# A change to a kernel

A Trainium2 kernel in Tile. Each change is traced through the code before it is run; then its result is given, and at the end why.

## The inputs

From the reference program:

~~~python
D_MODEL = 1024
BATCH = 1
SEQ = 256
DEPTH = 2
GRID_W = 64
CTX_LEN = 256
HEAD_DIM = 64
A_HEADS = 4
A_VDIM = 2 * HEAD_DIM
A_WIDTH = A_HEADS * A_VDIM
B_HEADS = 8
B_KV_HEADS = 2
B_REP = B_HEADS // B_KV_HEADS
B_WIDTH = B_HEADS * HEAD_DIM
A_Q_COLS = A_HEADS * 2 * HEAD_DIM
A_K_COLS = A_HEADS * 2 * HEAD_DIM
A_V_COLS = A_WIDTH
B_Q_COLS = B_HEADS * HEAD_DIM
B_K_COLS = B_KV_HEADS * HEAD_DIM
B_V_COLS = B_KV_HEADS * HEAD_DIM
IN_COLS = A_Q_COLS + A_K_COLS + A_V_COLS + B_Q_COLS + B_K_COLS + B_V_COLS
IN_SPLITS = (A_Q_COLS,
             A_Q_COLS + A_K_COLS,
             A_Q_COLS + A_K_COLS + A_V_COLS,
             A_Q_COLS + A_K_COLS + A_V_COLS + B_Q_COLS,
             A_Q_COLS + A_K_COLS + A_V_COLS + B_Q_COLS + B_K_COLS)
MIX_WIDTH = A_WIDTH + B_WIDTH
CONV_WIDTH = 3
MLP_HIDDEN = 4 * D_MODEL
ROPE_THETA = 10000.0
ROPE_FREQS = HEAD_DIM // 4
Q_BLOCK = 128
N_EVEN = (DEPTH + 1) // 2
N_ODD = DEPTH // 2
N_MOD = 6
EPS = 1e-6
DEPTH_2 = 1
def setup_inputs(seed=0):
    out = dict(first_inputs(seed))
    for name, value in second_inputs(seed + 1).items():
        if name != "x":
            out[name + "_2"] = value
    return out
def setup_inputs(seed=0):
    import zlib
    import numpy as np
    out = dict(_drawn_inputs(seed))
    spreads = {}
    factors = {'diff_lambda': 8.0,
     'diff_subln_g': 8.0,
     'q_norm_g': 8.0,
     'k_norm_g': 8.0,
     'conv_b': 8.0,
     'moba_q_gain_2': 5.832,
     'moba_k_gain_2': 4.59,
     'ffn_norm_g_2': 8.0,
     'peer_w_q_2': 3.982,
     'peer_sub_keys_2': 3.956,
     'peer_u_2': 4.364,
     'peer_v_2': 3.966}
    for name, (base, spread) in spreads.items():
        noise = np.random.default_rng([zlib.crc32(name.encode()), seed]).standard_normal(out[name].shape)
        drawn = base * np.exp(spread * noise) if base else spread * noise
        out[name] = __import__('jax').numpy.asarray(drawn.astype(out[name].dtype))
    for name, factor in factors.items():
        out[name] = (out[name] * factor).astype(out[name].dtype)
    return out
~~~

## The kernel

This version passes the check below. Parts that the changes do not touch are left out, as marked.

~~~python
import math
from contextlib import ExitStack, contextmanager
import numpy as np
import concourse.bass as bass
import concourse.tile as tile
from concourse import mybir
F32 = mybir.dt.float32
F32R = mybir.dt.float32r
BF16 = mybir.dt.bfloat16
I32 = mybir.dt.int32
U32 = mybir.dt.uint32
AF = mybir.ActivationFunctionType
OP = mybir.AluOpType
AX = mybir.AxisListType
PSUM = bass.MemoryType.PSUM
DRAM = bass.MemoryType.DRAM
D = 1024
KD = 8
S = 256
NT = 2
HID = 4096
ALPHA = float(4 ** 0.25)
EPS = 1e-6
NEG = -1e30
GRID_W = 64
LAM_INIT = 0.8 - 0.6 * math.exp(0.0)
RECT = ((0, 1, 16), (1, 2, 8), (2, 4, 5), (4, 8, 3), (8, 16, 1))
NCAND = sum((b - a) * w for a, b, w in RECT)
TL = 384
CD = 448
VG = D - CD
AHEAD = 6
LEAD = 10
NV = (2, 2)
FROM = 132
HOT, LAG = 8, 4
ROWS = 7
ORDERED = tuple(getattr(mybir.EngineType, e) for e in ("Activation", "DVE", "PE", "Pool"))
ENG0 = ("vs", "ss")
ENG1 = ("vs", "vv")
def shape_constants():
    f = np.float32
    t = np.arange(S)
    inv = (f(10000.0) ** (-np.arange(16, dtype=f) / f(16))).astype(f)
    ang = np.stack([t // GRID_W, t % GRID_W], -1).astype(f)[:, :, None] * inv
    c, s = np.cos(ang).astype(f), np.sin(ang).astype(f)
    rope_c = np.stack([c, c], 2).reshape(S, 64)
    rope_s = np.stack([-s, s], 2).reshape(S, 64)
    inv = (f(10000.0) ** (-np.arange(32, dtype=f) / f(32))).astype(f)
    ang = t.astype(f)[:, None] * inv[None]
    c, s = np.cos(ang).astype(f), np.sin(ang).astype(f)
    rot_c = np.concatenate([c, c], 1)
    rot_s = np.concatenate([-s, s], 1)
    tabs = np.stack([rope_c, rope_s, rot_c, rot_s], 1).reshape(2, 128, 4, 64)
    lg = np.log1p(-np.exp2(-5.0 - np.arange(8)))
    i = np.arange(128)
    rel = i[None, :] - i[:, None]
    tt = np.arange(S)[:, None]
    dec = np.stack([np.exp(tt * lg), 0.125 * np.exp(-tt * lg)], 1).reshape(2, 128, 2, 8).astype(f)
    causal = (rel >= 0).astype(f)
    m = np.arange(TL)
    dist = 255 - m
    n = np.maximum(dist, 0)
    nf = np.maximum(n, 1).astype(f)
    large = 16 + (np.log(nf / f(16)).astype(f) / f(math.log(2048 / 16)) * f(16)).astype(np.int32)
    buck = np.where(n < 16, n, np.minimum(large, 31))
    oh = np.zeros((33, TL), f)
    oh[buck, m] = 1.0
    oh[:, dist < 0] = 0.0
    oh[32, dist < 0] = 1.0
    ident = np.eye(128, dtype=f)
    iota = np.broadcast_to(np.arange(128, dtype=f), (128, 128)).copy()
    sel = np.zeros((4, 32, 2), f)
    sel[:, 0, 0] = sel[:, 1, 1] = 1.0
    return {"k_sel": sel.reshape(128, 2), "k_tabs": np.ascontiguousarray(tabs.astype(f)), "k_dec": dec, "k_causal": causal, "k_oh": oh, "k_ident": ident,
            "k_iota": iota}
class Net:
    def __init__(self, tc, ins, out, dbg):
        self.tc, self.nc, self.i, self.out, self.dbg = tc, tc.nc, ins, out, dbg
        self.bg = []
        self.n, self.pace, self.credit = 0, 1.0, 0.0
        self.rows, self.mod, self.gate = {}, {}, {}
    def name(self, p):
        self.n += 1
        return f"{p}{self.n}"
    def dump(self, key, ap):
        if self.dbg and key in self.dbg:
            self.nc.sync.dma_start(self.dbg[key], ap)
    def tick(self):
        self.credit += self.pace
        while self.credit >= 1.0:
            self.credit -= 1.0
            if self.bg and next(self.bg[0], 0) is None:
                self.bg.pop(0)
    def finish(self, g):
        for _ in g:
            pass
        if g in self.bg:
            self.bg.remove(g)
    def mm3(self, ps, a, b, ak, bk, start, stop):
        nc = self.nc
        nc.tensor.matmul(ps, ak(a[0]), bk(b[0]), start=start, stop=False, skip_group_check=True)
        nc.tensor.matmul(ps, ak(a[0]), bk(b[1]), start=False, stop=False, skip_group_check=True)
        self.last = nc.tensor.matmul(ps, ak(a[1]), bk(b[0]), start=False, stop=stop, skip_group_check=True)
    def slab(self, src, k0, c0, w=512, pool=None, aside=False):
        nc = self.nc
        self.tick()
        raw = self.raw.tile([128, 2, 512], F32, name="raw")
        nc.sync.dma_start(raw[:, :, :w], src[k0 * 128:(k0 + 2) * 128, c0:c0 + w].rearrange("(k p) n -> p k n", p=128))
        pool = pool or self.wsp
        hi = pool.tile([128, 2, 512], F32R, name="whi")
        lo = pool.tile([128, 2, 512], F32R, name="wlo")
        nc.scalar.activation(hi[:, :, :w], raw[:, :, :w], AF.Copy)
        (nc.gpsimd if aside else nc.vector).tensor_tensor(lo[:, :, :w], raw[:, :, :w], hi[:, :, :w].bitcast(F32),
                                                          op=OP.subtract)
        return hi, lo
    def split(self, full, hi, lo):
        self.nc.scalar.activation(hi, full, AF.Copy)
        return self.nc.vector.tensor_tensor(lo, full, hi.bitcast(F32), op=OP.subtract)
    def acc(self):
        return self.ps.tile([128, 512], F32, name="acc", bufs=4)
    def wk(self):
        return self.ps.tile([128, 512], F32, name="wk", bufs=4)
    def rsqrt(self, x, n):
        nc = self.nc
        p = self.sm
        t = p.tile([128, 16], I32, name="rs_i")
        y = p.tile([128, 16], F32, name="rs_y", bufs=8)
        z = p.tile([128, 16], F32, name="rs_z")
        nc.vector.tensor_scalar(t[:, :n], x.bitcast(I32), 1, None, op0=OP.arith_shift_right)
        nc.vector.tensor_scalar(y[:, :n].bitcast(I32), t[:, :n], -1.0, float(0x5f3759df), op0=OP.mult, op1=OP.add)
        for _ in range(3):
            nc.vector.tensor_tensor(z[:, :n], y[:, :n], y[:, :n], op=OP.mult)
            nc.vector.scalar_tensor_tensor(z[:, :n], z[:, :n], -0.5, x, op0=OP.mult, op1=OP.mult)
            nc.vector.scalar_tensor_tensor(y[:, :n], z[:, :n], 1.5, y[:, :n], op0=OP.add, op1=OP.mult)
        return y[:, :n]
    def rsqrt_of_sum(self, ss):
        nc = self.nc
        v = self.sm.tile([128, 1], F32, name="rv_v")
        nc.vector.tensor_scalar(v, ss, 1.0 / D, EPS, op0=OP.mult, op1=OP.add)
        y = self.sm.tile([128, 1], F32, name="rv_y")
        z = self.sm.tile([128, 1], F32, name="rv_z")
        q = self.sm.tile([128, 1], F32, name="rv_q")
        nc.scalar.activation(q, ss, AF.Sqrt, bias=self.eps, scale=1.0 / D)
        nc.vector.reciprocal(y, q)
        nc.vector.tensor_tensor(z, y, y, op=OP.mult)
        nc.vector.scalar_tensor_tensor(z, z, -0.5, v, op0=OP.mult, op1=OP.mult)
        o = self.sm.tile([128, 1], F32, name="rv_o", bufs=6)
        nc.vector.scalar_tensor_tensor(o, z, 1.5, y, op0=OP.add, op1=OP.mult)
        return o
    def rms(self, src):
        nc = self.nc
        j = self.wd.tile([128, D], BF16, name="junk", bufs=1)
        ss = self.sm.tile([128, 1], F32, name="rms_s")
        nc.scalar.activation(j, src, AF.Square, accum_out=ss)
        return self.rsqrt_of_sum(ss)
    def transpose_in(self, src, t, hT, A=None, B=None, kd=KD):
        nc = self.nc
        sl = slice(t * 128, (t + 1) * 128)
        for g in range(kd // 4):
            ks = slice(g * 4, g * 4 + 4)
            pair = isinstance(hT, tuple)
            full = self.wd.tile([128, 4, 128], F32, name="full", bufs=3) if pair else hT[:, ks, sl]
            p = self.wk()
            for k in range(4):
                nc.tensor.transpose(p[:, k * 128:(k + 1) * 128], src[:, (g * 4 + k) * 128:(g * 4 + k + 1) * 128],
                                    self.ident)
            if A is None:
                nc.vector.tensor_copy(full, p.rearrange("p (k n) -> p k n", k=4))
            else:
                for k in range(4):
                    kk = g * 4 + k
                    pk = p[:, k * 128:(k + 1) * 128]
                    if k % 2:
                        nc.scalar.activation(full[:, k, :], pk, AF.Identity, scale=A[:, kk:kk + 1],
                                             bias=0.0 if B is None else B[:, kk:kk + 1])
                    elif B is None:
                        ins = nc.vector.tensor_scalar(full[:, k, :], pk, A[:, kk:kk + 1], None, op0=OP.mult)
                    else:
                        nc.vector.tensor_scalar(full[:, k, :], pk, A[:, kk:kk + 1], B[:, kk:kk + 1],
                                                op0=OP.mult, op1=OP.add)
            if pair:
                ins = self.split(full, hT[0][:, ks, sl], hT[1][:, ks, sl])
        return ins
    def hT(self):
        return tuple(self.hp.tile([128, KD, S], F32R, name="hT", bufs=4) for _ in range(2))
    def x8(self, shape, dt=F32):
        return self.xp.tile(shape, dt, name="x8", bufs=3)
    def bcast(self, src, off, n=D, name="gb", pool=None, bufs=2):
        g = (pool or self.wd).tile([128, n], F32, name=name, bufs=bufs)
        self.nc.gpsimd.dma_start(g, bass.AP(tensor=src.tensor, offset=src.offset + off, ap=[[0, 128], [1, n]]))
        return g
    def lin_T(self, src, c0, n, acts, k=KD, skew=(), last=None, aside=()):
        for c in range(0, n, 512):
            w = min(512, n - c)
            slabs = {}
            for p0 in range(0, len(acts), 2):
                pair = acts[p0:p0 + 2]
                ps = [self.acc() for _ in pair]
                for k0 in range(0, k, 2):
                    if k0 not in slabs:
                        slabs[k0] = self.slab(src, k0, c0 + c, w, last if c + 512 >= n else None, c // 512 in aside)
                order = [(k0, x) for k0 in range(0, k, 2) for x in range(len(pair))]
                if c // 512 in skew:
                    order.sort(key=lambda o: o[1])
                for k0, x in order:
                    h, t = pair[x]
                    s = slice(t * 128, (t + 1) * 128)
                    for m in range(2):
# ... lines 210 to 214 left out
    def lin_F(self, hT, src, c0, first=False):
        if first:
            for (h, t), c, ps in self.lin_T(src, c0, 512, [(hT, 0), (hT, 1)], skew=(0,), aside=(0,)):
                o = self.wd.tile([128, 512], F32, name="mr", bufs=2)
# ... lines 219 to 235 left out
    def ada(self, l, g):
# ... lines 237 to 239 left out
        b = self.adp.tile([128, 512], F32, name="adab", bufs=1)
# ... lines 241 to 248 left out
        for n in range(2 * KD + 1):
            if n < 2 * KD:
                k, f = divmod(n, 2)
                raw[n] = self.adp.tile([128, 1024], F32, name="adaw", bufs=2)
# ... lines 253 to 263 left out
        rows = self.adp.tile([128, 512], F32, name="adar", bufs=2)
# ... lines 265 to 267 left out
        if g:
            gt = self.dr.tile([D], F32, name=f"gate{l}{g}")
# ... lines 270 to 274 left out
    def ada_fm(self, rows, name):
        nc = self.nc
        p = self.wk()
        for c in range(4):
            nc.tensor.transpose(p[:, c * 128:(c + 1) * 128], rows[:, c * 128:(c + 1) * 128], self.ident)
        t = self.cp.tile([128, 2, 16], F32, name=name)
        pv = p.rearrange("p (c j m) -> p m j c", c=4, j=4)
        for m in range(2):
            nc.vector.tensor_copy(t[:, m, :].rearrange("p (j c) -> p j c", j=4), pv[:, m, :, :])
        return t
    def add_norm(self, t, ps, gate):
        nc = self.nc
        r = self.wd.tile([128, D], F32, name="resid", bufs=2)
        sm = self.sm.tile([128, 2], F32, name="ln_s")
# ... lines 289 to 293 left out
        nm = self.sm.tile([128, 1], F32, name="ln_m")
        nc.vector.scalar_tensor_tensor(nm, sm[:, 0:1], sm[:, 1:2], self.rD, op0=OP.add, op1=OP.mult)
        j = self.wd.tile([128, D], BF16, name="junk", bufs=1)
        ss = self.sm.tile([128, 1], F32, name="ln_q")
        nc.scalar.activation(j, r, AF.Square, bias=nm, accum_out=ss)
        rs = self.rsqrt_of_sum(ss)
        nc.vector.tensor_scalar(r, r, nm, rs, op0=OP.add, op1=OP.mult)
        return r
    def affine_x(self, t, r, g, b):
        nc = self.nc
        nc.vector.tensor_tensor(self.X[:, t, :], r, g, op=OP.mult)
        nc.vector.tensor_tensor(self.X[:, t, :], self.X[:, t, :], b, op=OP.add)
    def affine_fm(self, gcol, bcol, sc, sh, name):
        nc = self.nc
        A = self.cp.tile([128, 8], F32, name=name + "A")
        B = self.cp.tile([128, 8], F32, name=name + "B")
        nc.vector.scalar_tensor_tensor(A, sc, 1.0, gcol, op0=OP.add, op1=OP.mult)
        nc.vector.scalar_tensor_tensor(B, sc, 1.0, bcol, op0=OP.add, op1=OP.mult)
        nc.vector.tensor_tensor(B, B, sh, op=OP.add)
        return A, B
    def mlp(self, l, hT, done, vectors):
# ... lines 315 to 317 left out
        def up(j):
            hid = self.x8([128, 2, 4, S], F32R)
            hids[j] = (hid[:, 0], hid[:, 1])
            for bs, ts, ps in self.lin_F(hT, w1, j * 512, first=(j == 0)):
                r = self.wd.tile([128, 512], F32, name="mr", bufs=2).rearrange("p (n t) -> p n t", n=ps.shape[1])
                nc.scalar.activation(r, ps, AF.Relu)
                nc.vector.tensor_tensor(r, r, r, op=OP.mult)
                self.split(r, hids[j][0][:, bs, ts], hids[j][1][:, bs, ts])
# ... lines 326 to 344 left out
        with self.tc.tile_pool(name=f"wx{l}", bufs=4, reuse_waits="tile") as wx:
# ... lines 346 to 352 left out
def staggered(n, first, second, lag):
    held = {}
    for k in range(n + lag):
        if k < n:
            held[k] = first(k)
        if k >= lag:
            second(k - lag, held.pop(k - lag))
def rope_apply(net, z, nh, cosT, sinT, dst, halfview, rstd=None):
    nc = net.nc
    n = nh * 64
    t1 = net.wa.tile([128, 512], F32, name="rp1", bufs=1)
    t2 = net.wa.tile([128, 512], F32, name="rp2", bufs=1)
# ... lines 365 to 383 left out
def head_rms(net, z, nh, scale=None):
    nc = net.nc
    n = nh * 64
    j = net.wa.tile([128, 512], F32, name="rp1", bufs=1)
    nc.scalar.activation(j[:, :n], z, AF.Square, scale=1.0 if scale is None else scale)
    ss = net.sm.tile([128, 8], F32, name="hss")
    nc.vector.tensor_reduce(ss[:, :nh], j[:, :n].rearrange("p (h d) -> p h d", h=nh), axis=AX.X, op=OP.add)
    nc.vector.tensor_scalar(ss[:, :nh], ss[:, :nh], 1.0 / 64, EPS, op0=OP.mult, op1=OP.add)
    r = net.rsqrt(ss[:, :nh], nh)
    if scale is not None:
        nc.vector.tensor_scalar(r, r, scale, None, op0=OP.mult)
    return r
def trans4(net, src, dst, n=4):
    nc = net.nc
    p = net.wk()
    for k in range(n):
        nc.tensor.transpose(p[:, k * 128:(k + 1) * 128], src[:, k * 128:(k + 1) * 128], net.ident)
    nc.scalar.activation(dst, p[:, :n * 128].rearrange("p (k t) -> p k t", k=n), AF.Copy)
def softmax_rows(net, sc, e):
    nc = net.nc
    m = net.sm.tile([128, 1], F32, name="smx")
    nc.vector.tensor_reduce(m, sc, axis=AX.X, op=OP.max, negate=True)
    ss = net.sm.tile([128, 1], F32, name="sms")
    nc.scalar.activation(e, sc, AF.Exp, bias=m, accum_out=ss)
    r = net.sm.tile([128, 1], F32, name="smr")
    nc.vector.reciprocal(r, ss)
    return r
def start(net, hL, hC):
    nc, tc, i = net.nc, net.tc, net.i
    w = i["attn_w_in"][0]
    m00 = net.cp.tile([128, 2, KD, 2], F32, name="m00")
    acts = [(hC, 0), (hC, 1), (hL, 0), (hL, 1)]
    ps = [net.acc() for _ in acts]
    with tc.tile_pool(name="start", bufs=1, reuse_waits="tile") as st:
        bias = st.tile([128, 2, KD], F32, name="bias")
        nc.sync.dma_start(bias, i["k_b00"])
        sel = st.tile([128, 2], F32, name="sel")
# ... lines 421 to 423 left out
        def modulation(k):
            a = st.tile([128, KD, 2, 128], F32, name="a00", bufs=3)
# ... lines 426 to 435 left out
            r = st.tile([128, 2, 128], F32, name="r00", bufs=2)
# ... lines 437 to 446 left out
        def products(k, _):
            for j, (h, t) in enumerate(acts):
                s = slice(t * 128, (t + 1) * 128)
                net.mm3(ps[j], h, sl[k], lambda q: q[:, k, s], lambda b: b[:, k % 2, :], k == 0, k == KD - 1)
        staggered(KD, modulation, products, 1)
    return list(zip(acts, ps))
def first_attention(net, hL, hC, kps):
    nc, tc, i = net.nc, net.tc, net.i
    w = i["attn_w_in"][0]
    with tc.tile_pool(name="at", bufs=1, reuse_waits="tile") as ap:
        net.wa = ap
        qA = net.wd.tile([128, 4, S], F32, name="gb", bufs=2)
        kA = net.x8([128, 4, 512])
        qB = net.wd.tile([128, 4, S], F32, name="gb", bufs=2)
        kB = ap.tile([128, 2, 512], F32, name="kB")
        vA = net.x8([128, 4, 512])
        vB = ap.tile([128, 4, 128], F32, name="vB")
# ... lines 464 to 467 left out
        lv = ap.tile([128, 4, 64], F32, name="lv")
        nc.gpsimd.dma_start(lv, bass.AP(tensor=i["diff_lambda"].tensor, offset=i["diff_lambda"].offset,
                                        ap=[[0, 128], [64, 4], [1, 64]]))
        lj = ap.tile([128, 64], F32, name="lj")
        ls = ap.tile([128, 2], F32, name="ls")
# ... lines 473 to 477 left out
        nlam = ap.tile([128, 1], F32, name="nlam")
# ... lines 479 to 481 left out
        gt = ap.tile([128, NT, 6, 64], F32, name="gt")
# ... lines 483 to 493 left out
        def key_tile(h, t):
            return (2 if h is hL else 0) + t
        def qk_chunk(acts, dstq):
            for (h, t), ps in acts:
                o = net.wa.tile([128, 512], F32, name="qk_o", bufs=2)
                if h is hL:
                    rope_apply(net, ps, 8, *((net.tabs[:, t, 0, :], net.tabs[:, t, 1, :]) if dstq is kA else
                                        (gt[:, t, 4, :], gt[:, t, 5, :])), o, (2, 16))
                else:
                    nc.scalar.activation(o, ps, AF.Copy)
                kt = key_tile(h, t) if dstq is kA else t
                trans4(net, o, dstq[:, :, kt * 128:(kt + 1) * 128])
# ... lines 506 to 508 left out
        def a_weights(t):
            s = slice(t * 128, (t + 1) * 128)
            ps = {}
            def scores(h):
                e = net.wd.tile([128, 2, 512], F32, name="resid", bufs=2)
# ... lines 514 to 519 left out
                nr = net.sm.tile([128, 1], F32, name="nr")
# ... lines 521 to 524 left out
            def turn(h, e):
                net.tick()
                ps[h] = ap.tile([128, 4, 128], F32, name="pT", bufs=4)
                trans4(net, e[:, 0, :], ps[h])
            staggered(4, scores, turn, 1)
            return ps
        def a_out(t, ps):
# ... lines 532 to 537 left out
            j = ap.tile([128, 512], F32, name="rp1", bufs=1)
            nc.scalar.activation(j, o_ps, AF.Square)
            ss = net.sm.tile([128, 8], F32, name="hss")
            nc.vector.tensor_reduce(ss[:, :4], j.rearrange("p (h d) -> p h d", h=4), axis=AX.X, op=OP.add)
            nc.vector.tensor_scalar(ss[:, :4], ss[:, :4], 1.0 / 128, EPS, op0=OP.mult, op1=OP.add)
            rs = net.rsqrt(ss[:, :4], 4)
            o = ap.tile([128, 512], F32, name="qk_o", bufs=2)
            ov = o.rearrange("p (h d) -> p h d", h=4)
# ... lines 546 to 548 left out
            f = ap.tile([128, 4, 128], F32, name="pT", bufs=4)
# ... lines 550 to 556 left out
        for (h, t), c, ps in net.lin_T(w, 2048, 256, ctx + lat):
            kt = key_tile(h, t)
            rs = head_rms(net, ps[:, 0:128], 2)
            o = net.wa.tile([128, 128], F32, name="bk_o", bufs=2)
# ... lines 561 to 568 left out
            od = net.wa.tile([128, 2, 2, 64], F32, name="bk_d", bufs=2)
# ... lines 570 to 572 left out
        for (h, t), c, ps in net.lin_T(w, 1536, 512, lat):
            rs = head_rms(net, ps, 8)
            o = net.wa.tile([128, 512], F32, name="qk_o", bufs=2)
# ... lines 576 to 579 left out
        def b_scores(n):
            t, h = divmod(n, 8)
            net.tick()
            r = slice(64 * (h % 2), 64 * (h % 2) + 64)
            if h % 2 == 0:
                e_b[0] = net.wd.tile([128, 2, 512], F32, name="resid", bufs=2)
            e = e_b[0][:, h % 2, :]
            sc = net.wk()
            nc.tensor.matmul(sc, qB[r, h // 2, t * 128:(t + 1) * 128], kB[r, h // 4, :], start=True, stop=True)
            rr = softmax_rows(net, sc, e)
            nc.vector.tensor_scalar(e, e, rr, None, op0=OP.mult)
            return e
        def b_out(n, e):
# ... lines 593 to 596 left out
            pT = ap.tile([128, 4, 128], F32, name="pT", bufs=4)
# ... lines 598 to 603 left out
            if h == 7:
                s = slice(t * 128, (t + 1) * 128)
                f = ap.tile([128, 4, 128], F32, name="pT", bufs=4)
# ... lines 607 to 610 left out
def conv_mix(net, hT, vec, yT):
# ... lines 612 to 615 left out
    with tc.tile_pool(name="cv", bufs=1, reuse_waits="tile") as cp:
        for half in range(2):
            gc = cp.tile([128, 4, S], F32, name="gc", bufs=2)
            up = cp.tile([128, 4, S + 2], F32, name="up", bufs=2)
            y = cp.tile([128, 4, S], F32, name="cy", bufs=2)
# ... lines 621 to 636 left out
def second_mixer(net, hT, rs, done):
# ... lines 638 to 640 left out
    with tc.tile_pool(name="m2", bufs=1, reuse_waits="tile") as mp:
# ... lines 642 to 648 left out
        for a in range(2):
            for (h, t), c, ps in net.lin_T(w, 512 * a, 512, act, skew=(0,) if a == 0 else (), aside=(0,) if a == 0 else ()):
                o = mp.tile([128, 512], F32, name="qk_o", bufs=2)
                dr = net.sm.tile([128, 8], F32, name="dr")
# ... lines 653 to 658 left out
        def r_scores(h):
            r = slice(64 * (h % 2), 64 * (h % 2) + 64)
            sp = net.wk()
            nc.tensor.matmul(sp[:, 0:256], qk[r, 1, h // 2, 0:128], qk[r, 0, h // 2, :], start=True, stop=True)
            nc.tensor.matmul(sp[:, 256:384], qk[r, 1, h // 2, 128:256], qk[r, 0, h // 2, 128:256],
                             start=True, stop=True)
            p = mp.tile([128, 3, 128], F32, name="rp", bufs=2)
            nc.vector.tensor_tensor(p[:, 0::2, :], sp[:, 0:384].rearrange("p (a b) -> p a b", a=3)[:, 0::2, :],
                                    net.causal[:, None, :].to_broadcast([128, 2, 128]), op=OP.mult)
            nc.scalar.activation(p[:, 1, :], sp[:, 128:256], AF.Copy)
            return p
        def r_out(h, p):
# ... lines 671 to 680 left out
            for t in range(NT):
                mv = net.sm.tile([128, 4, 2], F32, name="gn_m")
                for k in range(4):
                    st = net.sm.tile([128, 6], F32, name="gn_s")
                    nc.vector.bn_stats(st, o_ps[t][:, k * 128:(k + 1) * 128])
                    nc.vector.bn_aggr(mv[:, k, :], st)
                ve = net.sm.tile([128, 4], F32, name="gn_v")
# ... lines 688 to 694 left out
        mqk = mp.tile([128, 2, 4, S], F32, name="mqk")
        mv_ = mp.tile([128, NT, 512], F32, name="mvv")
        for a, g in ((0, gq), (1, gk)):
            for (h, t), c, ps in net.lin_T(w, 3072 + 512 * a, 512, act):
                hr = head_rms(net, ps, 8, rs[:, t:t + 1])
                o = mp.tile([128, 512], F32, name="qk_o", bufs=2)
# ... lines 701 to 706 left out
            nc.scalar.activation(mv_[:, t, :], ps, AF.Copy, scale=rs[:, t:t + 1])
        aT = net.hp.tile([128, 2, 4, S], F32R, name="hT", bufs=4)
        aT = (aT[:, 0], aT[:, 1])
        o_m, b_m = [net.acc() for _ in range(NT)], {}
        def m_scores(k):
            h, t = divmod(k, NT)
            n = (t + 1) * 128
            r = slice(64 * (h % 2), 64 * (h % 2) + 64)
            if t == 0:
                b_m[0] = mp.tile([128, 256], F32, name="bias", bufs=3)
                nc.gpsimd.dma_start(b_m[0], bass.AP(tensor=net.scr.tensor, offset=net.scr.offset + h * 128 * TL + 127,
                                                    ap=[[TL - 1, 128], [1, 256]]))
            sc = net.wk()
            nc.tensor.matmul(sc[:, :n], mqk[r, 0, h // 2, t * 128:(t + 1) * 128], mqk[r, 1, h // 2, :n],
                             start=True, stop=True)
            e = mp.tile([128, 256], F32, name="sme", bufs=4)[:, :n]
            nc.vector.tensor_tensor(e, sc[:, :n], b_m[0][:, 256 - n:256], op=OP.add)
            rr = softmax_rows(net, e, e)
            nc.vector.tensor_scalar(e, e, rr, None, op0=OP.mult)
            return e
        def m_out(k, e):
            h, t = divmod(k, NT)
            r = slice(64 * (h % 2), 64 * (h % 2) + 64)
            pT = mp.tile([128, 4, 128], F32, name="pT", bufs=2)
            trans4(net, e, pT[:, :t + 1, :], t + 1)
            for kt in range(t + 1):
                nc.tensor.matmul(o_m[t][r, (h // 2) * 128:(h // 2 + 1) * 128], mv_[:, kt, h * 64:h * 64 + 64],
                                 pT[:, kt, :], start=(kt == 0), stop=(kt == t), tile_position=(0, 64 * (h % 2)),
                                 skip_group_check=True)
        staggered(16, m_scores, m_out, 2)
        for t in range(NT):
            f = mp.tile([128, 4, 128], F32, name="pT", bufs=2)
            nc.vector.tensor_copy(f, o_m[t].rearrange("p (k t) -> p k t", k=4))
            s = slice(t * 128, (t + 1) * 128)
            net.split(f, aT[0][:, :, s], aT[1][:, :, s])
        for (h, t), c, ps in net.lin_T(w, 2048, 1024, act):
            s = slice(c * 512, (c + 1) * 512)
            g = mp.tile([128, 512], F32, name="qk_o", bufs=2)
            nc.scalar.activation(g, ps, AF.Silu, scale=rs[:, t:t + 1])
            nc.vector.tensor_tensor(ro[:, t, s], ro[:, t, s], g, op=OP.mult)
        m = [net.wd.tile([128, D], F32, name="gb", bufs=2) for _ in range(NT)]
        sg = [net.wd.tile([128, D], F32, name="resid", bufs=2) for _ in range(NT)]
        for (h, t), c, ps in net.lin_T(w, 5632, 1024, act):
            nc.scalar.activation(sg[t][:, c * 512:(c + 1) * 512], ps, AF.Sigmoid,
                                 scale=rs[:, t:t + 1])
        for (h, t), c, ps in net.lin_T(i["moba_w_branch_2"][0], 0, 1024, [(aT, 0), (aT, 1)], k=4):
            s = slice(c * 512, (c + 1) * 512)
            nc.vector.tensor_tensor(m[t][:, s], ps, sg[t][:, s], op=OP.mult)
        sg = [net.wd.tile([128, D], F32, name="resid", bufs=2) for _ in range(NT)]
        for (h, t), c, ps in net.lin_T(w, 4608, 1024, act):
            nc.scalar.activation(sg[t][:, c * 512:(c + 1) * 512], ps, AF.Sigmoid,
                                 scale=rs[:, t:t + 1])
        rT = net.hT()
        for t in range(NT):
            net.transpose_in(ro[:, t, :], t, rT)
        mT = net.hT()
        for (h, t), c, ps in net.lin_T(i["ret_w_branch_2"][0], 0, 1024, [(rT, 0), (rT, 1)], skew=(0, 1)):
            s = slice(c * 512, (c + 1) * 512)
            nc.vector.tensor_tensor(sg[t][:, s], ps, sg[t][:, s], op=OP.mult)
            nc.vector.tensor_tensor(m[t][:, s], m[t][:, s], sg[t][:, s], op=OP.add)
            if c == 1:
                net.transpose_in(m[t], t, mT)
        for (h, t), c, ps in net.lin_T(i["w_out_2"][0], 0, 1024, [(mT, 0), (mT, 1)], skew=(0, 1)):
            s = slice(c * 512, (c + 1) * 512)
            nc.vector.tensor_tensor(net.X[:, t, s], ps, net.X[:, t, s], op=OP.add)
            if c == 1:
                done(t)
def peer_keys(net, hT, rs, dst, then):
    nc, tc, i = net.nc, net.tc, net.i
    w = i["peer_w_q_2"][0]
    with tc.tile_pool(name="pk", bufs=1, reuse_waits="tile") as kp:
        subT = kp.tile([128, 16, 128], F32, name="subT")
        nc.gpsimd.dma_start(subT, i["k_subT"])
        for c in range(4):
            qf = kp.tile([128, 4, S], F32, name="qf", bufs=2)
            sl = []
            for k0 in range(0, KD, 2):
                sl.append(net.raw.tile([128, 2, 512], F32, name="raw"))
                nc.sync.dma_start(sl[-1], w[k0 * 128:(k0 + 2) * 128, c * 512:(c + 1) * 512].rearrange(
                    "(k p) n -> p k n", p=128))
            if c == 0:
                for t in range(NT):
                    s = slice(t * 128, (t + 1) * 128)
                    ps = net.acc()
                    for k in range(KD):
                        nc.tensor.matmul(ps, hT[:, k, s], sl[k // 2][:, k % 2, :], start=(k == 0), stop=(k == KD - 1))
                    o = net.wd.tile([128, 512], F32, name="mr", bufs=2)
                    nc.scalar.activation(o, ps, AF.Copy)
                    trans4(net, o, qf[:, :, s])
            else:
                for n in range(4):
                    ps = net.wk()[:, :S]
                    for k in range(KD):
                        nc.tensor.matmul(ps, sl[k // 2][:, k % 2, n * 128:(n + 1) * 128], hT[:, k, :],
                                         start=(k == 0), stop=(k == KD - 1))
                    nc.scalar.activation(qf[:, n, :], ps, AF.Copy)
            for t in range(NT):
                p = net.wk()
                for n in range(4):
                    nc.tensor.matmul(p[:, n * 128:(n + 1) * 128], qf[:, n, t * 128:(t + 1) * 128],
                                     subT[:, c * 4 + n, :], start=True, stop=True)
                nc.scalar.activation(dst[t][:, c * 4:c * 4 + 4, :], p.rearrange("p (n k) -> p n k", n=4), AF.Copy,
                                     scale=rs[:, t:t + 1])
            then(c)
def top16(net, sp, src, n, name, v, f, scale):
    nc = net.nc
    ix = sp.tile([128, 16], U32, name=name + "i")
    s2 = sp.tile([128, 128], F32, name="ts", bufs=2)
    nc.vector.max(v[:, 0:8], src)
    nc.vector.max_index(ix[:, 0:8], v[:, 0:8], src)
    yield
    nc.vector.match_replace(s2[:, :n], v[:, 0:8], src, -3e38)
    nc.vector.max(v[:, 8:16], s2[:, :n])
    yield
    nc.vector.max_index(ix[:, 8:16], v[:, 8:16], s2[:, :n])
    nc.scalar.activation(f, ix, AF.Copy, scale=scale)
@contextmanager
def in_order(tc):
    traced = tc.nc.cur_bb.bb.instructions
    n = len(traced)
    yield
    last = {}
    for x in traced[n:]:
        e = x.engine
        if e not in ORDERED:
            continue
        if e in last:
            tc.add_manual_dep(x, last[e].name, mybir.DependencyInfo(
                mybir.DependencyClass.NoSync, mybir.DependencyReason.DATA), reason="in order")
        last[e] = x
class Peer:
    def __init__(self, net, s, h2, pools):
        self.net, self.s, self.h2 = net, s, h2
        self.sp, self.rp = pools("route", 2), pools("rows", 1)
        sp = self.sp
        self.e = [sp.tile([128, 128], I32, name=f"e{t}", bufs=1) for t in range(NT)]
        self.ef = [sp.tile([128, 128], F32, name=f"ef{t}", bufs=1) for t in range(NT)]
        self.w = [sp.tile([128, 128], F32, name=f"w{t}", bufs=1) for t in range(NT)]
        self.iota = sp.tile([128, 128], F32, name="iota", bufs=1)
        net.nc.gpsimd.dma_start(self.iota, net.i["k_iota"])
        self.todo = []
        self.line, self.full, self.turns, self.count, self.masks = [], [], 0, 0, None
        self.gate, self.buf, self.sum = {}, None, [None, None]
        self.acc = None
    def route(self, t, h):
        net, sp, s = self.net, self.sp, self.s
        nc = net.nc
        o16 = slice(h * 16, h * 16 + 16)
        one = sp.tile([128, 2, 16], F32, name="one")
        two = sp.tile([128, 2, 16], F32, name="two")
        both = sp.tile([128, 2, NCAND], F32, name="both")
        cs, ci = both[:, 0, :], both[:, 1, :]
        yield from top16(net, sp, s[t][:, 2 * h, :], 128, "t1", one[:, 0, :], one[:, 1, :], 128.0)
        yield from top16(net, sp, s[t][:, 2 * h + 1, :], 128, "t2", two[:, 0, :], two[:, 1, :], 1.0)
        yield
        o = 0
        for a, b, wd in RECT:
            n = (b - a) * wd
            nc.vector.tensor_tensor(both[:, :, o:o + n].rearrange("p m (a b) -> p m a b", b=wd),
                                    one[:, :, a:b, None].to_broadcast([128, 2, b - a, wd]),
                                    two[:, :, None, :wd].to_broadcast([128, 2, b - a, wd]), op=OP.add)
            o += n
        yield
        v = sp.tile([128, 16], F32, name="v")
        pos = sp.tile([128, 16], F32, name="pos")
        yield from top16(net, sp, cs, NCAND, "t3", v, pos, -128.0)
        ef = self.ef[t][:, o16]
        j = sp.tile([128, 16, NCAND], F32, name="ej", bufs=1)
        for k in range(16):
            nc.scalar.activation(j[:, k, :], self.iota[:, :NCAND], AF.Square, scale=128.0, bias=pos[:, k:k + 1])
            if k % 8 == 7:
                yield
        nc.gpsimd.tensor_tensor(j, ci[:, None, :].to_broadcast([128, 16, NCAND]), j, op=OP.subtract)
        nm = sp.tile([128, 1], F32, name="nm")
        nc.scalar.activation(nm, v[:, 0:1], AF.Copy, scale=-1.0)
        g = sp.tile([128, 16], F32, name="g")
        ss = sp.tile([128, 1], F32, name="gsum")
        nc.scalar.activation(g, v, AF.Exp, bias=nm, accum_out=ss)
        yield
        yield
        nc.vector.tensor_reduce(ef, j, axis=AX.X, op=OP.max)
        nc.vector.tensor_copy(self.e[t][:, o16], ef)
        nc.vector.reciprocal(ss, ss)
        self.gate[t, h] = g, ss
    def row(self):
        self.turns += 1
        return self.rp.tile([128, D], F32, name=f"rows{self.turns % ROWS}")
    def gather(self, t, n):
        u = self.row()
        self.net.nc.gpsimd.indirect_dma_start(out=u, out_offset=None, in_=self.net.i["peer_u_2"][0],
                                              in_offset=bass.IndirectOffsetOnAxis(ap=self.e[t][:, n:n + 1], axis=0))
        return u
    def fetch(self):
        t, n = self.todo.pop(0)
        v = self.row()[:, :VG]
        self.net.nc.gpsimd.indirect_dma_start(out=v, out_offset=None, in_=self.net.i["k_vg"],
                                              in_offset=bass.IndirectOffsetOnAxis(ap=self.e[t][:, n:n + 1], axis=0))
        return t, self.w[t][:, n:n + 1], v
    def use(self, t, w, v, vector=False):
        net = self.net
        nc = net.nc
        if vector:
            if self.sum[t] is None:
                if self.buf is None:
                    self.buf = net.x8([128, NT, D])
                self.sum[t] = self.buf[:, t, :VG]
                nc.vector.tensor_scalar(self.sum[t], v, w, None, op0=OP.mult)
            else:
                nc.vector.scalar_tensor_tensor(self.sum[t], v, w, self.sum[t], op0=OP.mult, op1=OP.add)
            return
        dg = self.dp.tile([128, 128], F32, name="diag", bufs=3)
        nc.scalar.activation(dg, net.ident, AF.Copy, scale=w)
        first = self.acc[t][1] is None
        if first:
            self.acc[t][1] = net.acc()
        for ps, lo, hi in ((self.acc[t][0][:, CD:], 0, 512 - CD), (self.acc[t][1], 512 - CD, VG)):
            if lo < hi:
                nc.tensor.matmul(ps, dg, v[:, lo:hi], start=first, stop=False, skip_group_check=True)
    def turn(self, t):
        net, sp = self.net, self.sp
        nc = net.nc
        i1 = sp.tile([128, 128], I32, name="i1", bufs=1)
        nc.vector.tensor_scalar(i1, self.e[t], 7, None, op0=OP.arith_shift_right)
        x = sp.tile([128, 2, 128], F32, name="i12", bufs=1)
        nc.vector.tensor_copy(x[:, 0, :], i1)
        nc.vector.scalar_tensor_tensor(x[:, 1, :], x[:, 0, :], -128.0, self.ef[t], op0=OP.mult, op1=OP.add)
        p = net.wk()
        for k, src in enumerate((x[:, 0, :], x[:, 1, :], self.w[t])):
            nc.tensor.transpose(p[:, k * 128:(k + 1) * 128], src, net.ident)
        self.col = sp.tile([128, 3, 128], F32, name="col", bufs=1)
        nc.vector.tensor_copy(self.col, p[:, :384].rearrange("p (k t) -> p k t", k=3))
        self.neg = sp.tile([128, 2, 128], F32, name="neg", bufs=1)
        nc.scalar.activation(self.neg, p[:, :256].rearrange("p (k t) -> p k t", k=2), AF.Copy, scale=-1.0)
    def hot(self, out, c, n, w, engine):
        nc = self.net.nc
        if engine in "vg":
            if w is None:
                (nc.vector if engine == "v" else nc.gpsimd).tensor_scalar(out, self.iota, self.col[:, c, n:n + 1], None, op0=OP.is_equal)
            else:
                nc.vector.tensor_scalar(out, self.iota, self.col[:, c, n:n + 1], w, op0=OP.is_equal, op1=OP.mult)
            return
        nc.scalar.activation(out, self.iota, AF.Square, bias=self.neg[:, c, n:n + 1])
        nc.scalar.activation(out, out, AF.Relu, scale=-1.0, bias=1.0)
        if w is not None:
            nc.scalar.activation(out, out, AF.Copy, scale=w)
    def step(self, t, n=None, engines=None):
        net = self.net
        nc = net.nc
        if n is not None:
            if self.masks is None:
                self.masks = net.x8([128, HOT, 2, 128])
            a, b = (self.masks[:, self.count % HOT, j, :] for j in range(2))
            self.count += 1
            e = engines[n % len(engines)]
            self.hot(a, 0, n, self.col[:, 2, n:n + 1], e[0])
            self.hot(b, 1, n, None, e[1])
            self.line.append((n, a, b))
        while self.line and (n is None or len(self.line) > LAG):
            m, a, b = self.line.pop(0)
            k = m % 4
            if k == 0:
                self.p = net.wk()
            nc.tensor.matmul(self.p[:, k * 128:(k + 1) * 128], a, b, start=True, stop=True)
            if k == 3:
                self.full.append((m, self.p))
        while self.full and (n is None or n - self.full[0][0] >= 2 * LAG):
            m, p = self.full.pop(0)
            nc.scalar.activation(self.W[t][:, :, m - 3:m + 1].rearrange("p e t -> p t e"),
                                 p.rearrange("p (t e) -> p t e", t=4), AF.Copy)
    def load(self, p):
        v = self.row()[:, :2 * CD].rearrange("p (m d) -> p m d", m=2)
        self.net.nc.sync.dma_start(v, self.net.i["k_vd"][p])
        return v
    def dense(self, p, v, t):
        for m in range(2):
            self.net.nc.tensor.matmul(self.acc[t][0][:, :CD], self.W[t][:, 2 * p + m, :], v[:, m, :],
                                      start=(p == 0 and m == 0), stop=(p == 63 and m == 1), skip_group_check=True)
    def run(self, W):
        net = self.net
        nc = net.nc
        self.W, N = W, 2 * 128
        self.acc = [[net.acc(), None] for _ in range(NT)]
        routes = [self.route(n // 8, n % 8) for n in range(1, 16)]
        u, a, held, late, done = {}, {}, [], [], 0
        for n in range(-AHEAD, N + 3):
            m = n + AHEAD
            if m < N:
                u[m] = self.gather(m // 128, m % 128)
                t, h = m // 128, m % 128 // 16
                nv = NV[t]
                if self.todo and (m % 16 + 1) * nv // 16 > m % 16 * nv // 16:
                    held.append((n + AHEAD + 1, self.fetch()))
            if 0 <= n < N:
                t, k = n // 128, n % 16
                if k == 0:
                    a[n // 16] = self.sp.tile([128, 16], F32, name="a")
                x = u.pop(n)
                nc.vector.scalar_tensor_tensor(x, x, 1.0, self.h2[:, t, :], op0=OP.mult, op1=OP.mult,
                                               accum_out=a[n // 16][:, k:k + 1])
                if k == 15:
                    h = n % 128 // 16
                    w = self.w[t][:, h * 16:h * 16 + 16]
                    nc.scalar.activation(w, a.pop(n // 16), AF.Gelu)
                    late.append((n + 2, t, h, w))
            while late and late[0][0] <= n:
                _, t, h, w = late.pop(0)
                g, rs = self.gate[t, h]
                nc.vector.scalar_tensor_tensor(w, w, rs, g, op0=OP.mult, op1=OP.mult)
                self.todo += [(t, h * 16 + k) for k in range(16)]
                if (t, h) == (0, 7):
                    self.turn(0)
            while held and held[0][0] <= n:
                self.use(*held.pop(0)[1])
            k = n + 16 - LEAD
            if 0 <= k // 16 < 15 and k >= 0:
                next(routes[k // 16], None)
                if k % 16 == 15:
                    for _ in routes[k // 16]:
                        pass
            if n > FROM:
                to = min(128, (n - FROM) * 128 // (N - FROM))
                while done < to:
                    self.step(0, done, ENG0)
                    done += 1
        while held:
            self.use(*held.pop(0)[1])
        while done < 128:
            self.step(0, done, ENG0)
            done += 1
        self.step(0)
        self.turn(1)
        v = {}
        for n in range(128):
            if n % 4 == 0 and len(held) < 3 and n < 112:
                held.append(self.fetch())
            self.step(1, n, ENG1)
            if n % 4 == 3 and (len(held) > 2 or n > 112) and held:
                self.use(*held.pop(0))
            if n >= 112 and n % 4 == 0:
                p = len(v)
                v[p] = self.load(p)
# ... lines 1048 to 1075 left out
def build(tc, ins, out, dbg=None):
# ... lines 1077 to 1079 left out
    with ExitStack() as es:
        def pools(st, reuse="pool"):
            return lambda name, bufs=1, **k: st.enter_context(tc.tile_pool(name=name, bufs=bufs, reuse_waits=reuse, **k))
        P = pools(es)
# ... lines 1084 to 1088 left out
        net.ident = P("ident").tile([128, 128], F32, name="ident")
# ... lines 1090 to 1093 left out
        net.X = net.xp.tile([128, NT, D], F32, name="X")
        net.cT = cp.tile([128, KD, 32], F32, name="cT")
        craw = cp.tile([128, KD, 2], F32, name="craw")
        nc.sync.dma_start(craw, i["k_c"])
        nc.gpsimd.memset(net.cT, 0.0)
        warm = cp.tile([128, 1], F32, name="warm")
# ... lines 1100 to 1103 left out
        net.rD = cp.tile([128, 1], F32, name="rD")
        nc.vector.memset(net.rD, -1.0 / D)
        net.eps = cp.tile([128, 1], F32, name="eps")
        nc.vector.memset(net.eps, EPS)
        vec = cp.tile([128, 112], F32, name="vec")
# ... lines 1109 to 1112 left out
        with ExitStack() as e1:
# ... lines 1114 to 1116 left out
            net.adp = e3.enter_context(tc.tile_pool(name="adaw", bufs=1))
# ... lines 1118 to 1120 left out
            net.tabs = cp.tile([128, NT, 4, 64], F32, name="tabs")
            nc.gpsimd.dma_start(net.tabs, i["k_tabs"].rearrange("t p a d -> p t a d"))
            net.decay = cp.tile([128, NT, 2, 8], F32, name="decay")
            nc.gpsimd.dma_start(net.decay, i["k_dec"].rearrange("t p a h -> p t a h"))
            net.causal = cp.tile([128, 128], F32, name="causal")
# ... lines 1126 to 1130 left out
            net.scr = net.dr.tile([8, 128, TL], F32, name="scr")
            with tc.tile_pool(name="rel", bufs=1, reuse_waits="tile") as rp:
                rb = rp.tile([33, 8], F32, name="rb")
                nc.vector.memset(rb, NEG)
                nc.gpsimd.dma_start(rb[0:32, :], i["rel_bias_2"])
                oh = rp.tile([33, TL], F32, name="oh")
# ... lines 1137 to 1139 left out
                bt = rp.tile([8, TL], F32, name="bt")
                nc.scalar.activation(bt, p[0:8, :TL], AF.Copy)
                row = net.dr.tile([8, TL], F32, name="row")
# ... lines 1143 to 1149 left out
                def vectors():
                    box["gate"] = net.bcast(net.gate[l, k + 1], 0, name="gate", bufs=1)
                    box["g"] = net.bcast(i["ln_g"], (2 * l + k) * D)
                    box["b"] = net.bcast(i["ln_b"], (2 * l + k) * D)
# ... lines 1154 to 1167 left out
            def out_proj(src, yT, done, vectors, bufs):
                got = {}
                vectors()
                with tc.tile_pool(name="wo", bufs=bufs, reuse_waits="tile") as wo:
                    for (h, t), c, ps in net.lin_T(src, 0, 1024, [(yT, 0), (yT, 1)], skew=(0, 1), last=wo):
                        got.setdefault(t, []).append(ps)
                        if c == 1:
                            done(t, got[t])
            m01, m02 = net.mod[0, 1], net.mod[0, 2]
            A, B = net.affine_fm(gcol(0, 0), bcol(0, 0), m02[:, 0, 0:8], m01[:, 0, 8:16], "af0")
# ... lines 1178 to 1182 left out
            def AB1():
                if not af1:
                    net.finish(g10)
                    m10 = net.mod[1, 0]
                    af1.append(net.affine_fm(gcol(0, 1), bcol(0, 1), m10[:, 0, 8:16], m10[:, 0, 0:8], "af1"))
                return af1[0]
# ... lines 1189 to 1196 left out
            A, B = net.affine_fm(gcol(1, 0), bcol(1, 0), m12[:, 0, 0:8], m11[:, 0, 8:16], "af2")
# ... lines 1198 to 1201 left out
            rs = net.sm.tile([128, NT], F32, name="rs_in", bufs=1)
            def scale1(t):
                nc.vector.tensor_copy(rs[:, t:t + 1], net.rms(net.X[:, t, :]))
            A2 = cp.tile([128, 8], F32, name="af3A")
            B2 = cp.tile([128, 8], F32, name="af3B")
# ... lines 1207 to 1212 left out
            rs2 = net.sm.tile([128, NT], F32, name="rs_peer", bufs=1)
            def done2(t):
                net.dump(f"x5_{t}", net.X[:, t, :])
                if t == 0:
                    tail["T"] = net.hp.tile([128, KD, S], F32, name="hT", bufs=4)
# ... lines 1218 to 1231 left out
        with tc.tile_pool(name="work2", bufs=2, reuse_waits="tile") as net.wd:
# ... lines 1233 to 1235 left out
        W = [wp.tile([128, 128, 128], F32, name=f"W{t}") for t in range(NT)]
# ... lines 1237 to 1239 left out
_INS = ['x', 'ada_w', 'ada_b', 'attn_w_in', 'attn_w_out', 'diff_lambda', 'diff_subln_g', 'q_norm_g', 'k_norm_g',
# ... lines 1241 to 1258 left out
def kernel(**inputs):
# ... lines 1260 to 1263 left out
    for n, a in arrays(inputs).items():
        ins[f"in_{n}"] = a
        aps[n] = nc.dram_tensor(f"in_{n}", a.shape, mybir.dt.from_np(a.dtype), kind="ExternalInput").ap()
    out = nc.dram_tensor("out_0_dram", (1, S, D), F32, kind="ExternalOutput").ap()
# ... lines 1268 to 1272 left out
~~~

## The check

Each version is built for the chip and then run in the instruction-level simulator with its race detector on. The run must end, and the outputs must be finite and agree with the reference within bounds. A version can fail by a data race, a semaphore race, a deadlock, NaN or inf, wrong values, a read of memory that it has not written, or a refusal by the build. The simulator fills memory that was never written with NaN and refuses most reads of bytes that still belong to an earlier tile. Tile gives a tile its slot at its first write; tiles of one tag take their slots in the order in which the code first writes them, while other ready work may be reordered; a deadlock over slots is found when the kernel is built.

## Change 1, to the kernel above

~~~diff
--- before.py
+++ after.py
@@ -30,13 +30,13 @@
 CD = 448
 VG = D - CD
 AHEAD = 6
-LEAD = 10
+LEAD = 7
 NV = (2, 2)
 FROM = 132
 HOT, LAG = 8, 4
 ROWS = 7
 ORDERED = tuple(getattr(mybir.EngineType, e) for e in ("Activation", "DVE", "PE", "Pool"))
-ENG0 = ("vs", "ss")
+ENG0 = ("vs", "vs")
 ENG1 = ("vs", "vv")
 def shape_constants():
     f = np.float32
@@ -874,7 +874,7 @@
         j = sp.tile([128, 16, NCAND], F32, name="ej", bufs=1)
         for k in range(16):
             nc.scalar.activation(j[:, k, :], self.iota[:, :NCAND], AF.Square, scale=128.0, bias=pos[:, k:k + 1])
-            if k % 8 == 7:
+            if k % 4 == 3:
                 yield
         nc.gpsimd.tensor_tensor(j, ci[:, None, :].to_broadcast([128, 16, NCAND]), j, op=OP.subtract)
         nm = sp.tile([128, 1], F32, name="nm")
~~~

### Trace

1. Hunks.
- `LEAD` 10 → 7: shifts `k = n + 16 - LEAD` in `Peer.run`, so the trip at which each `route` generator is stepped and drained. Touches the trace order of writes to `self.e[t]`, `self.ef[t]`, `self.gate` against `gather`, `late`, `turn`.
- `ENG0` ("vs","ss") → ("vs","vs"): in `step(0, ...)` at odd n, mask `a` moves from ScalarE to VectorE; tile `self.masks` (tag x8), operands `iota`, `col`.
- `k % 4 == 3`: four yields in the Square loop instead of two; no new instruction or tile.

2. Yields in `route`. Each `top16` yields 2; three calls give 6. Two bare yields before the third `top16`, two after the Exp: 4. The Square loop gave 2, now 4. Old total 12, new total 14. The tail (`tensor_reduce(ef, ...)`, `tensor_copy(self.e[t][:, o16], ef)`, `reciprocal`, `self.gate[t, h] = g, ss`) is traced on the next() after the last yield: call 13 before, call 15 now. One next() is made per trip, k%16 = 0 is call 1, so the tail sits at k%16 = 12 before and k%16 = 14 now. The drain at k%16 = 15 finds nothing left.

3. Which trip writes the indices. `routes[r]` is `route((r+1)//8, (r+1)%8)` and writes `e[t][:, h*16:h*16+16]`, global rows m = 16(r+1) .. 16(r+1)+15.
- Old: k = n + 6, tail at k = 16r + 12, n = 16r + 6.
- New: k = n + 9, tail at k = 16r + 14, n = 16r + 5.
The loop starts at n = -6. Old k starts at 0; new k starts at 3. So for r = 0 the calls at k = 0, 1, 2 never happen, and step 2's mapping does not hold for it: k = 3..15 gives 13 calls, short of 15. The tail of `routes[0]` is then traced by the drain `for _ in routes[k // 16]` at k = 15, n = 6.

4. Is any gather traced before its indices are written? `u[m] = self.gather(m // 128, m % 128)` with m = n + 6 reads `self.e[t][:, n:n + 1]` at the top of the trip. First read of block r+1 is m = 16(r+1), n = 16r + 10.
- r = 0: written at the end of n = 6, read at n = 10 (m = 16).
- r = 7 (t = 1, h = 0): written n = 117, read n = 122 (m = 128).
- r = 14: written n = 229, read n = 234 (m = 240); the drain is k = 239, n = 230.
The write precedes the read in trace in each case, and Tile places the wait from the VectorE `tensor_copy` to the indirect DMA. Block 0 (`route(0, 0)`) is outside `routes`; its lines are left out and LEAD appears only in the printed line.

5. `self.gate[t, h]` is read in `late` at n + 2 after k == 15 of block b, n = 16b + 17; set at n ≤ 16b − 10. Present. `g` and `gsum` live in pool "route", bufs 2. The `g` of route block b+2 is first written at call 13 of r = b+1, k = 16(b+1) + 12, n = 16b + 19. The last reader of block b's `g` is traced at n = 16b + 17, two trips earlier, so the slot is releasable before the third tile needs it. In the old code that write was call 11, k = 16(b+1) + 10, n = 16b + 20. For b = 0: `g` of block 2 at n = 19, block 0 read at n = 17, block 1 written at the drain n = 6. At most two live; no slot cycle. The margin shrank from 3 trips to 2 and stays positive, which is what matters if `in_order` chains the engines.

6. Other route tags. `ej` (bufs 1), `one`, `two`, `both`, `v`, `pos`, `ts` are finished by the drain at k%16 = 15 before the next route begins at k%16 = 0. `turn(0)` at n = 129 reads `e[0]`, `ef[0]`, last written by r = 6 at n = 101. `turn(1)` follows the loop, after n = 229.

7. ENG0 odd n: `hot(a, 0, n, self.col[:, 2, n:n + 1], "v")` emits `tensor_scalar(out, self.iota, col, w, is_equal, mult)`. All operands are fp32 SBUF, start partition 0, both pointer scalars the same dtype, as the Trainium skill page "VectorE: DVE Perf Modes" requires. `col` is written in `turn(0)` at n = 129; steps start at n > 132. Value: ScalarE gave relu(1 − (iota − i1)²)·w, which is w at equality and 0 for integer difference ≥ 1; is_equal·w gives the same. Slot `count % 8` is rewritten 8 steps later, while its matmul is traced 4 steps later (`LAG`); Tile orders that write after the read.

8. No fault found. The riskiest places are the gather at m = 16, closed by the drain `if k % 16 == 15` at n = 6, and the `g` slot, closed by the `late` read at n = 16b + 17. Arithmetic is unchanged, so the version should pass; the caller of `run` is left out.

Verdict before the run: it passes the check (chance of passing: 91 in 100).

### Result

The version passed the check.

## Why change 1 passed

A near version read memory that it had not written, or went out of bounds:

~~~text
RuntimeError: Attempt to read data for sbuf tensor e0_9277 (id: 1583) accessed memory that's potentially conflicting with
  - pT_8257 (line 738, 
~~~

From that version to this one:

~~~diff
--- before.py
+++ after.py
@@ -31,5 +31,5 @@
 VG = D - CD
 AHEAD = 6
-LEAD = 12
+LEAD = 7
 NV = (2, 2)
 FROM = 132
~~~

The weak place is the trace order between `nc.vector.tensor_copy(self.e[t][:, o16], ef)` in `route` and the index read `self.e[t][:, n:n + 1]` in `gather`. The rule comes from the code and Tile's dependency tracking: a read waits only for writes traced before it.

With `k % 4 == 3`, `route` has 14 yields, so the copy is traced on the 15th `next()`, at `k % 16 == 14`. With `k = n + 16 - LEAD` that is trip n = 16r + LEAD − 2 for `routes[r]`. The first gather of those columns is m = 16(r+1), trip n = 16r + 10, at the top of the trip, ahead of the `next()`. The copy comes first only for LEAD ≤ 11.

`LEAD = 7` gives n = 16r + 5. `routes[0]` starts late, at k = 3, and the drain under `if k % 16 == 15` completes it at n = 6, before n = 10.

With `LEAD = 12` the copy falls on n = 16r + 10, after the gather in the same trip. The message names `e0_9277` conflicting with `pT_8257`; it does not name the reader. By the count above, the first read of `e0` traced ahead of its write is the gather at m = 16, column 16; `fetch` and `turn(0)` read those columns only after they are written. On a chip, stale bytes would serve as row indices (not run).

The trace in hindsight. Steps 3 and 4 decided it: write at n = 16r + 5 (n = 6 for r = 0), first read at n = 16r + 10; the numbers recount. The near version confirms this as the binding risk.

Step 2, "The drain at k%16 = 15 finds nothing left", fails for `routes[0]`, whose tail the drain traces; step 3 corrected it. Step 5, "block 1 written at the drain n = 6": that `g` is written by the 13th `next()`, in the same trip n = 6.

Step 4 rested on left-out lines for `route(0, 0)`; step 5's remark on `in_order` was a guess. The run settles both for the check.

To carry over. When a change adds yields to a generator stepped once per trip, or shifts its lead constant, recount the trip at which its last write is traced and compare it with the trip, and the position inside the trip, of the first read. Do the first generator separately, since the loop's start can cut its calls short.
